# Two-layer modulated attention, gated recurrence and mixture-of-experts block

A Trainium2 kernel in raw Bass, and a series of changes to it. Each change is traced through the code, then its result is given.

The kernel runs two layers over latent and context tokens: modulation, input projections, attention, a gated recurrence, a pooling branch and routed experts. Each engine has its own instruction stream inside one block, and named semaphores order the streams. The sync engine streams weight slabs through a two-slot ring in the order of `RING`, and the tensor engine consumes them into PSUM banks. The scalar engine loads constants and computes activations, the vector engine does much of the elementwise work and of the reductions, and the pool engine does powers, memsets and the indirect scatter and gather. Helper methods count each stream's increments, so that a wait names the running total it needs.

## The inputs

The reference program's inputs, by name, type and shape:

~~~text
x: float32 [1, 256, 1024]
c: float32 [1, 1024]
ctx: float32 [1, 256, 1024]
c_ctx: float32 [1024]
w_mod: float32 [2, 1024, 6144]
b_mod: float32 [2, 6144]
norm1_g: float32 [2, 1024]
norm2_g: float32 [2, 1024]
w_in: float32 [2, 1024, 2304]
w_out: float32 [2, 1024, 1024]
hgrn_lb: float32 [2, 2, 256]
hgrn_norm_g: float32 [2, 64]
pool_w: float32 [2, 4, 64, 64]
pool_scale: float32 [2, 256]
q_norm_g: float32 [2, 64]
k_norm_g: float32 [2, 64]
router_w: float32 [1024, 16]
router_b: float32 [16]
moe_w_gate: float32 [2, 16, 1024, 512]
moe_w_up: float32 [2, 16, 1024, 512]
moe_w_down: float32 [2, 16, 512, 1024]
~~~

## The kernel

This version passes the check below. Parts that the changes do not touch are left out, as marked.

~~~python
def build(nc, T, debug=None):
    import concourse.bass as bass
    from concourse import mybir
    from concourse.alu_op_type import AluOpType as ALU
    from contextlib import ExitStack
    f32, f32r, i32, u32, u8 = mybir.dt.float32, mybir.dt.float32r, mybir.dt.int32, mybir.dt.uint32, mybir.dt.uint8
    ACT, AX = mybir.ActivationFunctionType, mybir.AxisListType.X
    P = 128
    D = T["x"].shape[-1]
    SEQ, CTX = T["x"].shape[1], T["ctx"].shape[1]
    L = T["w_mod"].shape[0]
    KD = D // P
    HD = 64
    TT = SEQ + CTX
    NT = TT // P
    NE = T["router_w"].shape[1]
    NG = 4
    EG = NE // NG
    FE = T["moe_w_gate"].shape[-1]
    KF = FE // P
    CAP = TT
    EPS = 1e-6
    LEVELS = [1, 2, 4, 8, 16, 32, 64]
    SLAB = KD * 512
    NMOD, NIN, NWO = 6 * D // 512, 5, D // 512
    NSL = NMOD + NIN + NWO
    QK = 640
    NEG = -1e30
    ctx = ExitStack()
    with ctx:
        def sb(name, shape, dt=f32):
            return ctx.enter_context(nc.sbuf_tensor(name, shape, dt))
        def sem(name):
            return ctx.enter_context(nc.semaphore(name))
# ... lines 35 to 54 left out
        with ExitStack() as turn:
            tsb = lambda name, shape, dt=f32: turn.enter_context(nc.sbuf_tensor(name, shape, dt))
# ... lines 57 to 61 left out
        PLACE = [2, 0, 1, 3]
# ... lines 63 to 65 left out
        ps = [ctx.enter_context(nc.psum_tensor(f"bank{i}", [P, 512], f32)) for i in range(8)]
        X_s = nc.dram_tensor("expert_in", [2 * TT + CAP, D], f32).ap()
        Y_s = nc.dram_tensor("expert_out", [2 * TT + CAP, D], f32).ap()
        def cut(tensor, start):
            at = [start]
            def take(n):
                at[0] += n
                return tensor[:, at[0] - n:at[0]]
            return take
# ... lines 75 to 82 left out
        KG = [take(1024), take(1024)]
        QF = [take(1024), take(1024)]
        qk_same = take(1024)
        tots = [take(1024), take(1024)]
        KP = [take(1024).rearrange("p (c t) -> p c t", c=2) for _ in range(2)]
        QP = [take(2048).rearrange("p (c a t) -> p c a t", c=2, a=2) for _ in range(2)]
# ... lines 89 to 101 left out
        PT = take(1024).rearrange("p (b k) -> p b k", b=2)
# ... lines 103 to 106 left out
        ZW = 272
        take = cut(rows[:].rearrange("p a b -> p (a b)"), 0)
        Z = [take(4 * ZW).rearrange("p (c s t) -> p c s t", c=2, s=2) for _ in range(3)]
        A_s = rows[:].rearrange("p j (h t) -> p j h t", t=P)[:, :, 0:4, :]
        gn_half_1 = arena[:, 21504:22016]
        gn_half = [arena[:, 22016:22528], rows[:].rearrange("p a b -> p (a b)")[:, 3584:4096]]
        masks_f = arena[:, 8192:8192 + len(LEVELS) * P]
        zeros = arena[:, 19456:19456 + D]
        take = cut(arena, 0)
# ... lines 116 to 131 left out
        rsq = take(NT * 10).rearrange("p (j h) -> p j h", j=NT)
        lbr = take(8).rearrange("p (l c) -> p l c", l=2)
        lbe = take(16)
        lb = take(8).rearrange("p (l c) -> p l c", l=2)
        oml = take(8).rearrange("p (l c) -> p l c", l=2)
        rsm = take(96)
        wts = take(12).rearrange("p (a i) -> p a i", a=3)
# ... lines 139 to 142 left out
        LONG_FROM = P
        UNITS = 6 * NE
        ORDER = [[2, 3, 0, 1], [3, 2, 1, 0]]
        def proj_groups(l):
            lat = range(tiles_of(l))
            return ([("cq", j) for j in lat] + [("ck", j) for j in range(NT)]
                    + [("q", 0), ("q", 1), ("f", (0, 0)), ("f", (0, 1)), ("f", (1, 0)), ("f", (1, 1))] + [("v", j) for j in range(NT)]
                    + [("b", 0), ("b", 1)] + [("g", j) for j in lat])
        def tiles_of(l):
            return NT if l == 0 else SEQ // P
        PROJ = [proj_groups(l) for l in range(L)]
        QK_NORM = [{8: 0, 11: 1, 14: 2, 16: 3}, {6: 0, 8: 1, 10: 2, 12: 3}]
        QK_TURN = [{12: 0, 15: 1, 18: 2, 21: 3}, {9: 0, 11: 1, 13: 2, 15: 3}]
        NCONST, NGAIN = 16 * 8, 8
        m_ = lambda l, a: [("m", l, s) for s in a]
        w_ = lambda k, l, a: [(k, l, s) for s in a]
        IN_ORDER = (3, 4, 0, 1, 2)
        RING = (m_(0, range(5)) + w_("i", 0, IN_ORDER) + m_(0, range(5, 11)) + w_("o", 0, range(NWO)) + m_(0, [11]) + m_(1, [0, 1, 2])
                + m_(1, range(3, 8)) + w_("i", 1, IN_ORDER) + m_(1, [8, 9]) + w_("o", 1, range(NWO)) + m_(1, [10, 11]))
        RING_LOOP = [RING.index(("m", 1, 3)), len(RING)]
        AMONG = [{5: 5, 11: 6, 17: 7, 24: 8}, {8: 8}]
        AFTER_ATTN = [9, 9]
        IN_STATES = [[10], []]
        ROUTER_MODS = [[(1, 0), (1, 1), (1, 2)], [(1, 10), (1, 11)]]
        def wanted_half(l, z, w, a):
            if l == 0:
                return z.rearrange("p (n a w) -> p n a w", a=2, w=w)[:, :, a, :]
            return z.rearrange("p (c t) -> p c t", c=2)[:, :, 0:SEQ].rearrange("p c (n a w) -> p c n a w", a=2, w=w)[:, :, :, a, :]
        def wanted_q(l, z, tot, w, a, b):
            if l == 0:
                nb = 1024 // (2 * w)
                return wanted_half(l, z, w, a), tot.rearrange("p (n a) -> p n a", a=2)[:, :, b:b + 1].broadcast_to([P, nb, w])
            nb = SEQ // (2 * w)
            t = tot.rearrange("p (c n) -> p c n", c=2)[:, :, 0:2 * nb].rearrange("p c (n a) -> p c n a", a=2)[:, :, :, b:b + 1]
            return wanted_half(l, z, w, a), t.broadcast_to([P, 2, nb, w])
        def lane(l, z, w, a):
            return z[:, :, 0:tiles_of(l) * P].rearrange("p c (n a w) -> p c n a w", a=2, w=w)[:, :, :, a, :]
        def used(key):
            return RING.index(key) + 1
        def mod_bank(l, s):
            return 6 + s % 2 if (l, s) in [(0, a) for a in range(5)] + [(1, a) for a in range(3, 8)] else 7
        def mod_free(l, s):
            m = NMOD * l + s
            return m - 1 if mod_bank(l, s) != mod_bank(*divmod(m - 1, NMOD)) else m
        PH = [2 * NT, 6 * NT]
        names = """consts ident_in lb_in x_in cond_in gains mod_ev condm wl0 wl1 slab_used mod_mm ht ht_ev sqs rstd_d rstd_p rows_d
        proj proj_a proj_d sgm kq_d qk_p qkt qkt_ev sc scmax sexp pnorm ptr pt_ev pv pv_ev
        zbuf bpool dp ymm ymix hq zeroed dg dg_ev lvcp lvup lvdn lvmm lvA kgt kgt_ev umm umask stv omm o_ev ogn rd_p otr omix wo wo_ev
        lg sig ohs posm slots_d scat xl0 xl1 xtr x_round x_rest gate silu up a_d atr a_round a_rest w_round w_rest down y_d y_a ystore moe_used
        gat comb out_s vstep astep pstep lbx lbd memz pres
        ginit repack xdone proj_x condx o_fin qk_d2 modb gnb comb_a comb_v comb_p xtr2""".split()
        S = {n: sem("s_" + n) for n in names}
        gats = [sem(f"s_gathered{i}") for i in range(NT)]
        LONG = [{n: sem(f"s_long{l}_{n}") for n in "x xT w xe gu silu a aT aTe y yh ye store".split()} for l in range(L)]
        ml = [sem(f"s_expert_slab{i}") for i in range(6)]
        class Eng:
            def __init__(self, eng):
                self.e, self.n = eng, {}
            def up(self, name, k=1):
                self.n[name] = self.n.get(name, 0) + k
                return self.n[name]
            def wait(self, name, value):
                self.e.wait_ge(S[name], value)
            def next(self, name, k=1):
                self.e.wait_ge(S[name], self.up(name, k))
            def lag(self, name, value):
                if value > 0:
                    self.e.wait_ge(S[name], value)
            def step(self, ins, name):
                ins.then_inc(S[name], 1)
                self.e.wait_ge(S[name], self.up(name))
        block = ctx.enter_context(nc.Block())
        def w_view(w, cols):
            return w[:, cols].rearrange("(p k) n -> p k n", k=KD)
        def long_lists(eng, l):
            n_max = eng.value_load(offs[0:1, NE + 2:NE + 3], min_val=0, max_val=TT)
            return eng.If(n_max > LONG_FROM)
        @block.sync
        def _(sp):
            E = Eng(sp)
            n = [0]
            def slabs(upto):
                while n[0] < upto:
                    kind, l, c = RING[n[0]]
                    width = 256 if (kind, c) == ("i", 4) else 512
                    cols = slice(512 * c, 512 * c + width)
                    if kind == "o":
                        src = T["w_out"][l][:, cols].rearrange("(k p) n -> p k n", p=P)
                    else:
                        src = w_view(T["w_mod" if kind == "m" else "w_in"][l], cols)
                    E.lag("slab_used", n[0] - 1)
                    if n[0] in (RING_LOOP[0], RING_LOOP[0] + 1):
                        E.wait("moe_used", 4 + UNITS - (2 if n[0] % 2 == 0 else 1))
                    sp.dma_start(ring[:, n[0] % 2, :].rearrange("p (k n) -> p k n", k=KD)[:, :, 0:width], src).then_inc(S[f"wl{n[0] % 2}"], 16)
                    n[0] += 1
            sp.dma_start(cond[:, 0, :], T["c"][0].rearrange("(p k) -> p k", k=KD)).then_inc(S["cond_in"], 16)
            sp.dma_start(cond[:, 1, :], T["c_ctx"].rearrange("(p k) -> p k", k=KD)).then_inc(S["cond_in"], 16)
            slabs(2)
            for a, src in enumerate((T["x"][0], T["ctx"][0])):
                sp.dma_start(x_sb[64 * a:64 * a + 64, :, :], src.rearrange("(i p) d -> p i d", p=64)).then_inc(S["x_in"], 16)
                slabs(3 + a)
            for l in range(L):
                slabs(used(("o", l, NWO - 1)))
                wg, wu, wd = T["moe_w_gate"][l], T["moe_w_up"][l], T["moe_w_down"][l]
                def expert_slab(e, m):
                    k = m // 2
                    w = (wg, wu, wd)[k]
                    kk = KF if k == 2 else KD
                    src = w[e] if isinstance(e, int) else w[bass.ds(e, 1)].rearrange("o a b -> (o a) b")
                    src = src.rearrange("(p k) n -> p (k n)", k=kk)
                    h = slice(m % 2 * (SLAB // 2), (m % 2 + 1) * (SLAB // 2))
                    sp.dma_start(raw[k][:, h], src[:, h]).then_inc(ml[m], 16)
                def expert_rows(e, u):
                    at = sp.value_load(offs[0:1, e:e + 1] if isinstance(e, int) else offs[0:1, bass.ds(e, 1)],
                                       min_val=0, max_val=2 * TT)
                    sp.dma_start(xe[:, u, :], X_s[bass.ds(at, P), :]).then_inc(S[f"xl{u}"], 16)
                if l == 0:
                    slabs(used(("m", l, 11)))
                E.wait("slab_used", used(("o", l, NWO - 1)))
                for m in range(6):
                    expert_slab(0, m)
                slabs(RING_LOOP[l])
                E.next("scat", 16 * 2 * (NT if l == 0 else SEQ // P))
                E.next("slots_d", 1)
                for u in range(2):
                    expert_rows(u, u)
                def next_expert(i, u):
                    for m in range(6):
                        sp.wait_ge(S["w_rest"], i * 12 + (UNITS * l + 6 * u + m + 1))
                        expert_slab(i * 2 + (u + 1), m)
                    sp.wait_ge(S["xtr2"], i * 2 + ((NE + 1) * l + u + 1))
                    expert_rows(i * 2 + (2 + u), u)
# ... lines 275 to 278 left out
                if l == 0:
                    slabs(RING_LOOP[0] + 2)
                E.wait("moe_used", (UNITS + 4) * (l + 1))
                E.wait("ystore", 16 * (NE * (l + 1) + 1))
# ... lines 283 to 300 left out
        def _(pool):
            E = Eng(pool)
            g = nc.gpsimd
            def powr(dst, src, l_src, sem_out):
                E.step(g.tensor_tensor(dst, src, mhalf[:, 0:src.shape[-1]] if len(src.shape) == 2 else
                                       mhalf[:, 0:src.shape[1] * src.shape[2]].rearrange("p (a b) -> p a b", a=src.shape[1]),
                                       ALU.pow), sem_out)
            E.step(g.memset(mhalf, -0.5), "pstep")
            g.memset(pool_bd[:], 0.0).then_inc(S["memz"], 1)
            g.memset(ones[:], 1.0).then_inc(S["memz"], 1)
            g.memset(zeros, 0.0).then_inc(S["memz"], 1)
            E.wait("memz", 3)
            g.dma_start(Y_s[0:P, 0:64], ones[:, 0:64]).then_inc(S["ystore"], 16)
            for l in range(L):
                nt2 = NT if l == 0 else SEQ // P
                E.next("rstd_d")
                powr(rstd[:, 0:NT], ss[:, 0:NT], None, "rstd_p")
                M = 8
                E.wait("ht", PH[l])
                for z in Z:
                    E.step(g.memset(z[:, :, :, :], 0.0), "zbuf")
                E.next("kq_d")
                powr(rsq, ssq, None, "qk_p")
                E.next("bpool", 2)
                n_ = ZW - 1
# ... lines 326 to 329 left out
                def finish(zsum, p0, c, half):
                    E.step(g.tensor_tensor(dv(p0, c), zsum[p0:p0 + 64, c, :, M - half:M - half + SEQ], ic(p0, c), ALU.mult), "pstep")
                    E.step(g.tensor_tensor(dv(p0, c), dv(p0, c), x0(p0, c), ALU.subtract), "dp")
                finish(Z[1], 0, 0, 1)
                n_ -= 2
# ... lines 335 to 369 left out
                for j in range(nt2):
                    E.next("ogn")
                    powr(rsq[:, j, 0:4], ssq[:, j, 0:4], None, "rd_p")
                E.next("rstd_d")
                powr(rstd[:, 0:nt2], ss[:, 0:nt2], None, "rstd_p")
                E.next("slots_d")
                if l == 0:
                    E.wait("ginit", 16)
                tiles = range(NT) if l == 0 else range(SEQ // P)
                for i in tiles:
                    for c in range(2):
                        g.indirect_dma_start(out=X_s, out_offset=bass.IndirectOffsetOnAxis(ap=idx[:, c, i:i + 1], axis=0),
                                             in_=rows[:, i, :], in_offset=None).then_inc(S["scat"], 16)
                with pool.Fori(0, NE) as e:
                    pool.wait_ge(S["y_a"], e + ((NE + 1) * l + 2))
# ... lines 385 to 390 left out
                for i in tiles:
                    for c in range(2):
                        g.indirect_dma_start(out=yg[:, i, c, :], out_offset=None, in_=Y_s[0:2 * TT, :],
                                             in_offset=bass.IndirectOffsetOnAxis(ap=idx[:, c, i:i + 1], axis=0)
                                             ).then_inc(gats[i], 16)
# ... lines 396 to 403 left out
        def _(pe):
            E = Eng(pe)
            mm, tr = nc.tensor.matmul, nc.tensor.transpose
            n = [0]
            def slab_in(key):
                assert RING[n[0]] == key
                s = n[0] % 2
                pe.wait_ge(S[f"wl{s}"], 16 * (n[0] // 2 + 1))
                n[0] += 1
                return ring[:, s, :].rearrange("p (k n) -> p k n", k=KD)
            def rows_transposed(i):
                for kk in range(2):
                    g_ = E.n.get("ht", 0)
                    E.lag("ht_ev", g_ - 1)
                    for k in range(4):
                        last = tr(ps[2 + g_ % 2][:, k * P:(k + 1) * P], rows[:, i, 4 * kk + k::KD], ident[:])
                    last.then_inc(S["ht"], 1)
                    E.up("ht")
            def mod_slab(l, s):
                if (l, s) in ((0, 0), (1, 4)):
                    E.next("condm")
                E.lag("mod_ev", mod_free(l, s))
                w = slab_in(("m", l, s))
                for k in range(KD):
                    last = mm(ps[mod_bank(l, s)][:], cmix[:, k, :], w[:, k, :], start=(k == 0), stop=(k == KD - 1))
                last.then_inc(S["slab_used"], 1)
            for l in range(L):
                nt2 = NT if l == 0 else SEQ // P
                for s in (range(5) if l == 0 else [7]):
                    mod_slab(l, s)
                if l == 0:
                    E.wait("ident_in", 16)
                for i in range(NT):
                    E.next("rows_d")
                    rows_transposed(i)
                E.wait("ht_ev", E.n["ht"])
                pg = [0]
                def proj(out, k, lhsT, rhs):
                    return mm(out, lhsT, rhs, start=(k == 0), stop=(k == KD - 1))
                def group():
                    b = 4 + E.n.get("proj", 0) % 4
                    E.lag("proj_d", E.n.get("proj", 0) - 3)
                    E.up("proj")
                    return ps[b]
                def qk_turned(j):
                    E.next("qk_d2")
                    g_ = E.n.get("qkt", 0)
                    E.lag("qkt_ev", g_ - 1)
                    for c in range(4 if j < nt2 else 0):
                        tr(ps[g_ % 2][:, c * P:(c + 1) * P], qkr[:, j % 2, c * P:(c + 1) * P], ident[:])
                    tr(ps[2 + g_ % 2][:, 0:P], qkr[:, j % 2, 4 * P:5 * P], ident[:]).then_inc(S["qkt"], 1)
                    E.up("qkt")
                E.wait("mod_ev", NMOD * l + (5 if l == 0 else 8))
                if l == 0:
                    E.wait("consts", NCONST)
                    E.wait("memz", 3)
                gi = 0
                for s in IN_ORDER:
                    tc, tk = [((0, 128, 256, 384), None), ((0, 128), (256, 512)), ((256, 384), (0, 256)),
                              ((), (0, 512)), ((), (0, 256))][s]
                    w = slab_in(("i", l, s))
                    jobs = [(c, None) for c in tc] + [(None, j) for j in (range(NT if s in (1, 4) else nt2) if tk else ())]
                    nq = nt2 * P if s == 2 else TT
                    for c, j in jobs:
                        b = group()
                        for k in range(KD):
                            if j is None:
                                nn = nt2 * P if s == 0 and c < 256 else nq
                                last = proj(b[:, 0:nn], k, w[:, k, c:c + 128], actT[:, k, 0:nn])
# ... lines 473 to 475 left out
                        if (c, j) == jobs[-1]:
                            pe.wait_ge(S["proj"], E.n["proj"])
                            pe.sem_inc(S["slab_used"], 1)
                        if gi in QK_TURN[l]:
                            qk_turned(QK_TURN[l][gi])
# ... lines 481 to 484 left out
                def scores(u):
                    j, h = units[u]
                    a = 64 * (h // 4)
                    g_ = E.n.get("sc", 0)
                    E.lag("sexp", g_ - 2)
                    keys = slice(0, TT) if j < SEQ // P else slice(SEQ, TT)
                    nk = keys.stop - keys.start
                    mm(ps[g_ % 3][:, 0:nk], qT[a:a + 64, h % 4, j * P:(j + 1) * P], kT[a:a + 64, keys],
                       start=True, stop=True).then_inc(S["sc"], 1)
                    E.up("sc")
                def values(u):
                    j, h = units[u]
                    kt = range(NT) if j < SEQ // P else range(SEQ // P, NT)
                    E.next("pnorm")
                    g_ = E.n.get("ptr", 0)
                    E.lag("pt_ev", g_ - 1)
                    for m, _ in enumerate(kt):
                        last = tr(ps[3 + g_ % 2][:, m * P:(m + 1) * P], Pb[:, g_ % 4, m * P:(m + 1) * P], ident[:])
                    last.then_inc(S["ptr"], 1)
                    E.up("ptr")
                    return g_, kt
                def outv(u, g_, kt):
                    j, h = units[u]
                    E.next("pt_ev")
                    E.lag("pv_ev", g_ - 1)
                    for m, t_ in enumerate(kt):
                        last = mm(ps[5 + g_ % 2][0:64, 0:P], qkv[:, t_, QK + 64 * (h // 4):QK + 64 * (h // 4) + 64],
                                  PT[:, g_ % 2, m * P:(m + 1) * P], start=(m == 0), stop=(m == len(kt) - 1))
                    last.then_inc(S["pv"], 1)
                    E.up("pv")
# ... lines 515 to 526 left out
                E.wait("pv_ev", E.n["pv"])
                E.wait("mod_ev", NMOD * l + max(AMONG[l].values()) + 1)
                E.next("dp", 4)
                for c in range(2):
# ... lines 531 to 539 left out
                for v, w in enumerate(LEVELS):
# ... lines 541 to 543 left out
                    if v == 1:
                        E.next("dg_ev")
                        E.wait("mod_ev", NMOD * l + AFTER_ATTN[l] + 1)
                    for j in range(nt2):
                        E.lag("lvA", E.n.get("lvmm", 0) + 1 - 2 * nt2)
# ... lines 549 to 602 left out
                def logits(i):
                    E.wait("ht_ev", E.n["ht"] - 2 * (nt2 - 1 - i) if i == nt2 - 1 else E.n["ht"] - 2)
                    for k in range(KD):
                        last = mm(ps[4][:, i * NE:(i + 1) * NE], actT[:, k, i * P:(i + 1) * P], rw[:, k, :],
                                  start=(k == 0), stop=(k == KD - 1))
                    return last
# ... lines 609 to 629 left out
                def x_transposed(u, h):
                    for k in range(4 * h, 4 * h + 4):
                        last = tr(ps[X0 + h][:, (k % 4) * P:(k % 4 + 1) * P], xe[:, u, k::KD], ident[:])
                    last.then_inc(S["xtr2" if h else "xtr"], 1)
# ... lines 634 to 636 left out
                def half_slab(i, u, m, banks, act2, kk):
                    pe.wait_ge(S["w_rest"], i * 12 + (UNITS * l + 6 * u + m + 1))
                    w = split[:, PLACE[(6 * u + m) % 4]].rearrange("p a (k n) -> p a k n", k=kk // 2)
                    for h, bank in enumerate(banks):
                        for k in range(kk // 2):
                            ka = m % 2 * (kk // 2) + k
                            for a, b in ((0, 0), (0, 1), (1, 0)):
                                last = mm(ps[bank][:], act2[:, a, ka, :], w[:, b, k, 512 * h:512 * h + 512],
                                          start=(ka == 0 and a + b == 0), stop=(ka == kk - 1 and a == 1))
                    last.then_inc(S["moe_used"], 1)
                with pe.Fori(0, NE // 2) as i:
                    for u in range(2):
# ... lines 649 to 657 left out
                        for k in range(KF):
                            last = tr(ps[AB][:, k * P:(k + 1) * P], act_e[:, k::KF], ident[:])
                        last.then_inc(S["atr"], 1)
                        x_transposed(1 - u, 1)
# ... lines 662 to 669 left out
                with long_lists(pe, l):
# ... lines 671 to 673 left out
                    with pe.Fori(0, NE) as e:
                        for j in range(nj):
                            pe.wait_ge(O["x"], e * (16 * nj) + 16 * (j + 1))
                            for k in range(KD):
                                last = tr(ps[X0 + k // 4][:, (k % 4) * P:(k % 4 + 1) * P], xe[:, 0, k::KD], ident[:])
                            last.then_inc(O["xT"], 1)
                            pe.wait_ge(O["xe"], e * (2 * nj) + 2 * (j + 1))
# ... lines 681 to 686 left out
                            for k in range(KF):
                                last = tr(ps[AB][:, k * P:(k + 1) * P], act_e[:, k::KF], ident[:])
                            last.then_inc(O["aT"], 1)
                            pe.wait_ge(O["aTe"], e * nj + (j + 1))
# ... lines 691 to 696 left out
                if l == 0:
                    E.wait("mod_ev", NMOD + 3)
                    for s in range(3, 7):
                        mod_slab(1, s)
        @block.scalar
        def _(act):
            E = Eng(act)
            A = nc.scalar.activation
            def copy(o, i):
                return A(o, i, ACT.Copy)
            def bias(l, a, b):
                act.dma_start(mod[:, a:b, :].rearrange("p a n -> p (a n)"),
                              T["b_mod"][l:l + 1, a * D:b * D].broadcast_to([P, (b - a) * D])).then_inc(S["modb"], 16)
            def norm_gain(l, name, halves=(0, 1)):
                for h in halves:
                    dst = gn_half_1 if (name, h) == ("norm1_g", 1) else gn_half[h]
                    act.dma_start(dst, T[name][l:l + 1, 512 * h:512 * h + 512].broadcast_to([P, 512])).then_inc(S["gnb"], 16)
            def gains(l):
                act.dma_start(gain_qk[:, 0, :], T["q_norm_g"][l:l + 1, :].broadcast_to([P, HD])).then_inc(S["gains"], 16)
                act.dma_start(gain_qk[:, 1, :], T["k_norm_g"][l:l + 1, :].broadcast_to([P, HD])).then_inc(S["gains"], 16)
                act.dma_start(gain_o[:], T["hgrn_norm_g"][l:l + 1, :].broadcast_to([P, HD])).then_inc(S["gains"], 16)
                for gi in range(4):
                    a = 64 * (gi % 2)
                    act.dma_start(pool_bd[a:a + 64, gi // 2, a:a + 64], T["pool_w"][l, gi]).then_inc(S["gains"], 16)
                act.dma_start(pool_sc[:], T["pool_scale_cols"][l]).then_inc(S["gains"], 16)
            E.wait("cond_in", 32)
            E.step(A(cond[:], cond[:], ACT.Silu), "condx")
            for l_ in range(2):
                act.dma_start(lbr[:, l_, :], T["hgrn_lb_cols"][l_]).then_inc(S["lb_in"], 16)
            bias(0, 0, 2)
            E.next("lbd")
            E.step(A(lbe[:, 0:8], lbe[:, 0:8], ACT.Exp), "lbx")
            E.wait("wl0", 32)
            act.dma_start(gn[:, 0, :], T["norm1_g"][0:1, :].broadcast_to([P, D])).then_inc(S["modb"], 16)
            E.wait("x_in", 32)
            act.dma_start(ident[:], T["k_ident"]).then_inc(S["ident_in"], 16)
            def head_constants():
                bias(0, 2, 6)
                act.dma_start(before[:], T["k_before"]).then_inc(S["consts"], 16)
                act.dma_start(headsep[:], T["k_headsep"]).then_inc(S["consts"], 16)
                act.dma_start(masks_f, T["k_masks"].rearrange("p a b -> p (a b)")).then_inc(S["consts"], 16)
                act.dma_start(rope[:], T["k_rope"]).then_inc(S["consts"], 16)
                act.dma_start(invcnt[:], T["k_invcnt"]).then_inc(S["consts"], 16)
                act.dma_start(rw[:], T["router_w"].rearrange("(p k) e -> p k e", k=KD)).then_inc(S["consts"], 16)
                act.dma_start(rb[:], T["router_b"].rearrange("(a e) -> a e", a=1).broadcast_to([P, NE])).then_inc(S["consts"], 16)
                act.dma_start(rconst, T["k_router"]).then_inc(S["consts"], 16)
                E.wait("memz", 3)
                gains(0)
            for l in range(L):
                nt2 = NT if l == 0 else SEQ // P
                E.wait("x_in", 32)
                def squares(tiles, ts, jb):
                    for i in range(tiles):
                        if l:
                            E.wait("comb_p" if i % 2 else "comb", i // 2 + 1)
                        E.step(A(jb, x_sb[:, ts[i], :], ACT.Square, accum_out=ss[:, i:i + 1]), "sqs")
                squares(NT, range(NT), junk2 if l else junk[:, 0, :])
                if l == 0:
                    E.wait("mod_ev", 1)
                    head_constants()
                def ht_evac(n, mixed):
                    for _ in range(n):
                        for kk in range(2):
                            g_ = E.n.get("ht", 0)
                            i = htile[0]
                            E.next("ht")
                            if mixed:
                                dst = actT[:].rearrange("p k (s t) -> p (k s) t", s=2)[:, 8 * kk:8 * kk + 8, 64 * i:64 * i + 64]
                                src = ps[2 + g_ % 2][:].rearrange("p (a t) -> p a t", t=64)
                            else:
                                dst = actT[:, 4 * kk:4 * kk + 4, i * P:(i + 1) * P]
                                src = ps[2 + g_ % 2][:].rearrange("p (a t) -> p a t", t=P)
                            E.step(copy(dst, src), "ht_ev")
                        htile[0] += 1
                htile = [0]
                if l:
                    bias(1, 5, 6)
                ht_evac(NT, True)
                norm_gain(l, "norm2_g")
                if l == 0:
                    act.dma_start(X_s[2 * TT:2 * TT + CAP, :].rearrange("(a p) d -> p a d", p=P),
                                  zeros.unsqueeze(1).broadcast_to([P, CAP // P, D])).then_inc(S["ginit"], 16)
                def qk_out(j):
                    g_ = E.n.get("qkt", 0)
                    E.next("qkt")
                    if j < nt2:
                        E.step(copy(qT[:, :, j * P:(j + 1) * P], ps[g_ % 2][:].rearrange("p (c t) -> p c t", c=4)), "astep")
                    E.step(copy(kT[:, j * P:(j + 1) * P], ps[2 + g_ % 2][:, 0:P]), "qkt_ev")
                for gi, (kind, a) in enumerate(PROJ[l]):
                    g_ = E.n.get("proj", 0)
                    b = ps[4 + g_ % 4]
                    E.next("proj")
# ... lines 789 to 812 left out
                for u in range(len(units) + 2):
                    if u < len(units):
# ... lines 815 to 818 left out
                        E.lag("ptr", g_ - 3)
                        E.step(A(Pb[:, g_ % 4, 0:nk], ps[g_ % 3][:, 0:nk], ACT.Exp, bias=nmx[:, u:u + 1], scale=HD ** -0.5,
                                 accum_out=rsum[:, u:u + 1]), "sexp")
                    if u >= 2:
# ... lines 823 to 860 left out
                for i in range(nt2):
                    E.next("xdone")
                    E.step(A(junk2, x_sb[:, (i if l == 0 else 2 * i), :], ACT.Square, accum_out=ss[:, i:i + 1]), "sqs")
                htile = [0]
                ht_evac(nt2, False)
# ... lines 866 to 871 left out
                def w_rounded(i, u, m):
                    act.wait_ge(ml[m], i * 32 + 16 * (b16 + u + 1))
                    act.wait_ge(S["moe_used"], i * 12 + ((UNITS + 4) * l + 6 * u + m + 1))
                    copy(split[:, PLACE[(6 * u + m) % 4], 0, :], raw[m // 2][:, m % 2 * (SLAB // 2):(m % 2 + 1) * (SLAB // 2)]
                         ).then_inc(S["w_round"], 1)
                def x_rounded(i, u, h):
                    act.wait_ge(S["xtr2" if h else "xtr"], i * 2 + (b17 + u + 1))
                    copy(xs[:, 0, 4 * h:4 * h + 4, :], ps[X0 + h][:].rearrange("p (k s) -> p k s", k=4)).then_inc(S["x_round"], 1)
# ... lines 880 to 895 left out
                w_rounded(0, 0, 0)
                E.wait("slab_used", RING_LOOP[l] - 1)
                w_rounded(0, 0, 1)
                for h in range(2):
                    x_rounded(0, 0, h)
                E.wait("slab_used", RING_LOOP[l])
                w_rounded(0, 0, 2)
                act.sem_inc(S["y_a"], 1)
                E.wait("scat", 16 * 2 * (NT if l == 0 else NT + SEQ // P))
                if l == 0:
                    bias(1, 2, 5)
                    E.wait("gnb", 48)
                    norm_gain(1, "norm1_g", (1,))
                    gains(1)
                with act.Fori(0, NE // 2 - 1) as i:
                    for u in range(2):
# ... lines 912 to 924 left out
        def _(dve):
            E = Eng(dve)
            v = nc.vector
            def st(ins):
                E.step(ins, "vstep")
            def tt(o, a, b, op, name="vstep"):
                E.step(v.tensor_tensor(o, a, b, op), name)
            def conditioning(a, c, name="vstep"):
                E.step(v.tensor_copy(cmix[:, :, 64 * a:64 * a + 64], cond[:, c, :].unsqueeze(2).broadcast_to([P, KD, 64])), name)
            def mod_out(l, s):
                seg, half = s // 2, s % 2
                biases = {(0, 0): 2, (0, 4): 3, (1, 0): 4, (1, 4): 5, (1, 10): 6}
                if (l, s) in biases:
                    E.wait("modb", 16 * biases[l, s])
                if (l, s) in ((1, 2), (1, 3)):
                    E.wait("gnb", 16 * (s + 1))
                if s == 8:
                    E.wait("gnb", 32 + 64 * l)
                E.wait("slab_used", used(("m", l, s)))
                dst = mod[:, seg, 512 * half:512 * half + 512]
                tt(dst, ps[mod_bank(l, s)][:], dst, ALU.add, "mod_ev")
                if seg in (1, 4):
                    gain = gn[:, 0, 512 * half:512 * half + 512] if (l, seg) == (0, 1) else \
                        gn_half_1 if (l, s) == (1, 3) else gn_half[half]
                    st(v.scalar_tensor_tensor(out=dst, in0=dst, scalar=1.0, in1=gain, op0=ALU.add, op1=ALU.mult))
                if (l, s) == (1, 3):
                    conditioning(1, 0, "condm")
            E.next("condx")
            conditioning(0, 0)
            conditioning(1, 1, "condm")
            E.wait("lb_in", 32)
            tt(lbe[:, 8:12], lbr[:, 0, :], lbr[:, 1, :], ALU.max)
            tt(lbe[:, 0:4], lbr[:, 0, :], lbe[:, 8:12], ALU.subtract)
            tt(lbe[:, 4:8], lbr[:, 1, :], lbe[:, 8:12], ALU.subtract, "lbd")
            E.next("lbx")
            tt(lbe[:, 8:12], lbe[:, 0:4], lbe[:, 4:8], ALU.add)
            st(v.reciprocal(lbe[:, 12:16], lbe[:, 8:12]))
            tt(lbe[:, 0:4], lbe[:, 0:4], lbe[:, 12:16], ALU.mult)
            tt(lbe[:, 4:8], lbe[:, 4:8], lbe[:, 12:16], ALU.mult)
            tt(lb[:, 0, :], lbe[:, 0:4], lbe[:, 0:4], ALU.subtract)
            tt(lb[:, 1, :], lbe[:, 0:4], lbe[:, 4:8], ALU.add)
            tt(lb[:, 1, :], lb[:, 1, :], lbe[:, 0:4], ALU.subtract)
            st(v.tensor_scalar(lb[:], lb[:], 1e-30, None, ALU.max))
            st(v.tensor_scalar(oml[:], lb[:], -1.0, 1.0, ALU.mult, ALU.add))
            for l in range(L):
                nt2 = NT if l == 0 else SEQ // P
                if l == 0:
                    for s in range(4):
                        mod_out(0, s)
                def norm_rows(n, ts, seg):
                    E.next("sqs", n)
                    E.step(v.tensor_scalar(ss[:, 0:n], ss[:, 0:n], 1.0 / D, EPS, ALU.mult, ALU.add), "rstd_d")
                    E.next("rstd_p")
                    for i in range(n):
                        st(v.scalar_tensor_tensor(out=rows[:, i, :], in0=x_sb[:, ts[i], :], scalar=rstd[:, i:i + 1],
                                                  in1=mod[:, seg + 1, :], op0=ALU.mult, op1=ALU.mult))
                        tt(rows[:, i, :], rows[:, i, :], mod[:, seg, :], ALU.add, "rows_d")
                norm_rows(NT, range(NT), 0)
                if l == 0:
                    E.wait("consts", NCONST)
                    st(v.tensor_copy(masks[:].rearrange("p a b -> p (a b)"), masks_f))
                mod_out(l, 4 if l == 0 else 7)
                E.wait("gains", 16 * NGAIN * (l + 1))
                def qk_stats():
                    tt(sqk, qkv[:, :, 0:QK], qkv[:, :, 0:QK], ALU.mult)
                    st(v.tensor_reduce(ssq, sqk.rearrange("p j (h d) -> p j h d", d=HD), AX, ALU.add))
                    E.step(v.tensor_scalar(ssq, ssq, 1.0 / HD, EPS, ALU.mult, ALU.add), "kq_d")
                def qk_made(j):
                    qk = qkv[:, j, 0:QK].rearrange("p (h d) -> p h d", d=HD)
                    tt(qk, qk, rsq[:, j, :].unsqueeze(2).broadcast_to([P, 10, HD]), ALU.mult)
# ... lines 995 to 1016 left out
                for gi, (kind, a) in enumerate(PROJ[l]):
# ... lines 1018 to 1024 left out
                    elif kind == "f":
                        d, c = a
                        E.next("sgm")
                        o_ = oml[:, l, 2 * d + c:2 * d + c + 1]
                        l_ = lb[:, l, 2 * d + c:2 * d + c + 1]
                        fs, ks = f_t[d][:, c * 512:(c + 1) * 512], KG[d][:, c * 512:(c + 1) * 512]
                        st(v.tensor_scalar(fs, fs, o_, l_, ALU.mult, ALU.add))
                        E.step(v.tensor_scalar(ks, ks, o_, None, ALU.mult), "proj_d")
                    elif kind == "g":
                        E.next("sgm")
# ... lines 1035 to 1051 left out
                def mixcols(k, a, j):
                    o = actT[a:a + 64, k, :]
                    if l == 0:
                        return o.rearrange("p (i s t) -> p i s t", i=4, s=2)[:, 2 * (j % 2):2 * (j % 2) + 2, j // 2, :]
                    return o[:, j * P:(j + 1) * P]
                units = [(j, h) for j in range(nt2) for h in range(8)]
                for u in range(len(units) + 3):
                    if u < len(units):
# ... lines 1060 to 1063 left out
                        st(v.reduce_max(mx[:, u:u + 1], ps[g_ % 3][:, 0:nk], AX))
                        E.step(v.tensor_scalar(nmx[:, u:u + 1], mx[:, u:u + 1], -HD ** -0.5, None, ALU.mult), "scmax")
                    if 1 <= u <= len(units):
                        j, h = units[u - 1]
                        nk = TT if j < SEQ // P else CTX
                        g_ = E.n.get("sexp", 0)
                        E.next("sexp")
                        st(v.reciprocal(rinv[:, u - 1:u], rsum[:, u - 1:u]))
                        E.step(v.tensor_scalar(Pb[:, g_ % 4, 0:nk], Pb[:, g_ % 4, 0:nk], rinv[:, u - 1:u], None, ALU.mult), "pnorm")
                    if u - 1 in AMONG[l]:
                        mod_out(l, AMONG[l][u - 1])
# ... lines 1075 to 1156 left out
                R = cut(rtmp, 0)
# ... lines 1158 to 1167 left out
                def first_max(dst, src, groups, n, top, tmp, red):
                    st(v.tensor_reduce(top, r3(src, n), AX, ALU.max))
                    tt(r3(tmp, n), r3(src, n), bc(top, groups, n), ALU.is_equal)
                    tt(r3(tmp, n), r3(tmp, n), rconst[:, 0:n].unsqueeze(1).broadcast_to([P, groups, n]) if n == NE else
                       rconst[:, NE - n:NE].unsqueeze(1).broadcast_to([P, groups, n]), ALU.mult)
                    st(v.tensor_reduce(red, r3(tmp, n), AX, ALU.max))
                    tt(r3(dst, n), r3(tmp, n), bc(red, groups, n), ALU.is_equal)
# ... lines 1175 to 1218 left out
                def w_rest(i, u, m):
                    dve.wait_ge(S["w_round"], i * 12 + (UNITS * l + 6 * u + m + 1))
                    pl = PLACE[(6 * u + m) % 4]
                    v.tensor_tensor(split[:, pl, 1, :], raw[m // 2][:, m % 2 * (SLAB // 2):(m % 2 + 1) * (SLAB // 2)],
                                    split[:, pl, 0, :].bitcast(f32), ALU.subtract).then_inc(S["w_rest"], 1)
                def x_rest(i, u, h):
                    dve.wait_ge(S["x_round"], i * 4 + (2 * b17 + 2 * u + h + 1))
                    v.tensor_tensor(xs[:, 1, 4 * h:4 * h + 4, :], ps[X0 + h][:].rearrange("p (k s) -> p k s", k=4),
                                    xs[:, 0, 4 * h:4 * h + 4, :].bitcast(f32), ALU.subtract).then_inc(S["x_rest"], 1)
                def expert_dve(i, u, more):
                    for m in (3, 4, 5):
# ... lines 1230 to 1235 left out
                    v.tensor_tensor(acs[:, 1], ps[AB][:].rearrange("p (k s) -> p k s", k=KF), acs[:, 0].bitcast(f32),
                                    ALU.subtract).then_inc(S["a_rest"], 1)
                    x_rest(i, u + 1, 1)
                    if more:
# ... lines 1240 to 1303 left out
def kernel(**inputs):
# ... lines 1305 to 1316 left out
    for name, a in named.items():
        a = _np.ascontiguousarray(a)
        arrays["in_" + name] = a
        T[name] = nc.dram_tensor("in_" + name, a.shape, _mybir.dt.from_np(a.dtype), kind="ExternalInput").ap()
    T["out"] = nc.dram_tensor("out_latent", inputs["x"].shape, _mybir.dt.float32, kind="ExternalOutput").ap()
# ... lines 1322 to 1325 left out
~~~

## The check

Each version is built for the chip and then run in the instruction-level simulator with its race detector on. The run must end, and the outputs must be finite and agree with the reference within bounds. A version can fail by a data race (a PSUM bank conflict among them), a semaphore race, a deadlock, NaN or inf, wrong values, a read of memory that it has not written, or a refusal by the build. The simulator fills memory that was never written with NaN and refuses most reads of bytes that still belong to an earlier tile.

## Change 1, to the kernel above

~~~diff
--- before.py
+++ after.py
@@ -153,7 +153,7 @@
         PROJ = [proj_groups(l) for l in range(L)]
         QK_NORM = [{8: 0, 11: 1, 14: 2, 16: 3}, {6: 0, 8: 1, 10: 2, 12: 3}]
         QK_TURN = [{12: 0, 15: 1, 18: 2, 21: 3}, {9: 0, 11: 1, 13: 2, 15: 3}]
-        NCONST, NGAIN = 16 * 8, 8
+        NCONST, NGAIN = 16 * 10, 8
         m_ = lambda l, a: [("m", l, s) for s in a]
         w_ = lambda k, l, a: [(k, l, s) for s in a]
         IN_ORDER = (3, 4, 0, 1, 2)
@@ -185,7 +185,7 @@
             m = NMOD * l + s
             return m - 1 if mod_bank(l, s) != mod_bank(*divmod(m - 1, NMOD)) else m
         PH = [2 * NT, 6 * NT]
-        names = """consts ident_in lb_in x_in cond_in gains mod_ev condm wl0 wl1 slab_used mod_mm ht ht_ev sqs rstd_d rstd_p rows_d
+        names = """consts ident_in x_in cond_in gains mod_ev condm wl0 wl1 slab_used mod_mm ht ht_ev sqs rstd_d rstd_p rows_d
         proj proj_a proj_d sgm kq_d qk_p qkt qkt_ev sc scmax sexp pnorm ptr pt_ev pv pv_ev
         zbuf bpool dp ymm ymix hq zeroed dg dg_ev lvcp lvup lvdn lvmm lvA kgt kgt_ev umm umask stv omm o_ev ogn rd_p otr omix wo wo_ev
         lg sig ohs posm slots_d scat xl0 xl1 xtr x_round x_rest gate silu up a_d atr a_round a_rest w_round w_rest down y_d y_a ystore moe_used
@@ -240,7 +240,6 @@
             slabs(2)
             for a, src in enumerate((T["x"][0], T["ctx"][0])):
                 sp.dma_start(x_sb[64 * a:64 * a + 64, :, :], src.rearrange("(i p) d -> p i d", p=64)).then_inc(S["x_in"], 16)
-                slabs(3 + a)
             for l in range(L):
                 slabs(used(("o", l, NWO - 1)))
                 wg, wu, wd = T["moe_w_gate"][l], T["moe_w_up"][l], T["moe_w_down"][l]
@@ -454,9 +453,6 @@
                     tr(ps[2 + g_ % 2][:, 0:P], qkr[:, j % 2, 4 * P:5 * P], ident[:]).then_inc(S["qkt"], 1)
                     E.up("qkt")
                 E.wait("mod_ev", NMOD * l + (5 if l == 0 else 8))
-                if l == 0:
-                    E.wait("consts", NCONST)
-                    E.wait("memz", 3)
                 gi = 0
                 for s in IN_ORDER:
                     tc, tk = [((0, 128, 256, 384), None), ((0, 128), (256, 512)), ((256, 384), (0, 256)),
@@ -721,14 +717,10 @@
                 act.dma_start(pool_sc[:], T["pool_scale_cols"][l]).then_inc(S["gains"], 16)
             E.wait("cond_in", 32)
             E.step(A(cond[:], cond[:], ACT.Silu), "condx")
-            for l_ in range(2):
-                act.dma_start(lbr[:, l_, :], T["hgrn_lb_cols"][l_]).then_inc(S["lb_in"], 16)
             bias(0, 0, 2)
-            E.next("lbd")
-            E.step(A(lbe[:, 0:8], lbe[:, 0:8], ACT.Exp), "lbx")
-            E.wait("wl0", 32)
             act.dma_start(gn[:, 0, :], T["norm1_g"][0:1, :].broadcast_to([P, D])).then_inc(S["modb"], 16)
             E.wait("x_in", 32)
+            E.wait("wl0", 32)
             act.dma_start(ident[:], T["k_ident"]).then_inc(S["ident_in"], 16)
             def head_constants():
                 bias(0, 2, 6)
@@ -740,6 +732,8 @@
                 act.dma_start(rw[:], T["router_w"].rearrange("(p k) e -> p k e", k=KD)).then_inc(S["consts"], 16)
                 act.dma_start(rb[:], T["router_b"].rearrange("(a e) -> a e", a=1).broadcast_to([P, NE])).then_inc(S["consts"], 16)
                 act.dma_start(rconst, T["k_router"]).then_inc(S["consts"], 16)
+                for l_ in range(2):
+                    act.dma_start(lbr[:, l_, :], T["hgrn_lb_cols"][l_]).then_inc(S["consts"], 16)
                 E.wait("memz", 3)
                 gains(0)
             for l in range(L):
@@ -776,6 +770,8 @@
                 if l == 0:
                     act.dma_start(X_s[2 * TT:2 * TT + CAP, :].rearrange("(a p) d -> p a d", p=P),
                                   zeros.unsqueeze(1).broadcast_to([P, CAP // P, D])).then_inc(S["ginit"], 16)
+                    E.next("lbd")
+                    E.step(A(lbe[:, 0:8], lbe[:, 0:8], ACT.Exp), "lbx")
                 def qk_out(j):
                     g_ = E.n.get("qkt", 0)
                     E.next("qkt")
@@ -952,20 +948,22 @@
             E.next("condx")
             conditioning(0, 0)
             conditioning(1, 1, "condm")
-            E.wait("lb_in", 32)
-            tt(lbe[:, 8:12], lbr[:, 0, :], lbr[:, 1, :], ALU.max)
-            tt(lbe[:, 0:4], lbr[:, 0, :], lbe[:, 8:12], ALU.subtract)
-            tt(lbe[:, 4:8], lbr[:, 1, :], lbe[:, 8:12], ALU.subtract, "lbd")
-            E.next("lbx")
-            tt(lbe[:, 8:12], lbe[:, 0:4], lbe[:, 4:8], ALU.add)
-            st(v.reciprocal(lbe[:, 12:16], lbe[:, 8:12]))
-            tt(lbe[:, 0:4], lbe[:, 0:4], lbe[:, 12:16], ALU.mult)
-            tt(lbe[:, 4:8], lbe[:, 4:8], lbe[:, 12:16], ALU.mult)
-            tt(lb[:, 0, :], lbe[:, 0:4], lbe[:, 0:4], ALU.subtract)
-            tt(lb[:, 1, :], lbe[:, 0:4], lbe[:, 4:8], ALU.add)
-            tt(lb[:, 1, :], lb[:, 1, :], lbe[:, 0:4], ALU.subtract)
-            st(v.tensor_scalar(lb[:], lb[:], 1e-30, None, ALU.max))
-            st(v.tensor_scalar(oml[:], lb[:], -1.0, 1.0, ALU.mult, ALU.add))
+            def head_dve():
+                E.wait("consts", NCONST)
+                st(v.tensor_copy(masks[:].rearrange("p a b -> p (a b)"), masks_f))
+                tt(lbe[:, 8:12], lbr[:, 0, :], lbr[:, 1, :], ALU.max)
+                tt(lbe[:, 0:4], lbr[:, 0, :], lbe[:, 8:12], ALU.subtract)
+                tt(lbe[:, 4:8], lbr[:, 1, :], lbe[:, 8:12], ALU.subtract, "lbd")
+                E.next("lbx")
+                tt(lbe[:, 8:12], lbe[:, 0:4], lbe[:, 4:8], ALU.add)
+                st(v.reciprocal(lbe[:, 12:16], lbe[:, 8:12]))
+                tt(lbe[:, 0:4], lbe[:, 0:4], lbe[:, 12:16], ALU.mult)
+                tt(lbe[:, 4:8], lbe[:, 4:8], lbe[:, 12:16], ALU.mult)
+                tt(lb[:, 0, :], lbe[:, 0:4], lbe[:, 0:4], ALU.subtract)
+                tt(lb[:, 1, :], lbe[:, 0:4], lbe[:, 4:8], ALU.add)
+                tt(lb[:, 1, :], lb[:, 1, :], lbe[:, 0:4], ALU.subtract)
+                st(v.tensor_scalar(lb[:], lb[:], 1e-30, None, ALU.max))
+                st(v.tensor_scalar(oml[:], lb[:], -1.0, 1.0, ALU.mult, ALU.add))
             for l in range(L):
                 nt2 = NT if l == 0 else SEQ // P
                 if l == 0:
@@ -981,8 +979,7 @@
                         tt(rows[:, i, :], rows[:, i, :], mod[:, seg, :], ALU.add, "rows_d")
                 norm_rows(NT, range(NT), 0)
                 if l == 0:
-                    E.wait("consts", NCONST)
-                    st(v.tensor_copy(masks[:].rearrange("p a b -> p (a b)"), masks_f))
+                    head_dve()
                 mod_out(l, 4 if l == 0 else 7)
                 E.wait("gains", 16 * NGAIN * (l + 1))
                 def qk_stats():
~~~

The change moves the `lbr` load onto `consts` and its arithmetic into `head_dve`, moves the `Exp` after `ht_evac`, and drops some prefetch calls and the tensor engine's `consts` and `memz` waits. Two things are to be checked: whether the constants and memsets are ordered before the tensor engine reads them, and whether the `lbd` and `lbx` exchange completes without a cycle of waits.

The ten DMAs in `head_constants` add 160 to `consts`, which equals `NCONST`, and `head_dve` waits for it. On the vector engine `head_dve` precedes `mod_out(l, 4 if l == 0 else 7)`, the fifth addition to `mod_ev`. The tensor engine waits for `mod_ev` at 5 before its projections, so every constant has landed. The pool engine passes `E.wait("memz", 3)` before `powr` steps `rstd_p`, and `norm_rows` needs `rstd_p` ahead of `head_dve`. The memsets are therefore ordered as well.

The vector engine increments `lbd` and stops at `E.next("lbx")`. The scalar engine reaches `E.next("lbd")` after `ht_evac(NT, True)`, which takes `ht` from the transposes. Those need `ident_in`, `rows_d` and five `mod_slab` calls, the last asking for `mod_ev` at 3.

Before `head_dve` begins, `norm_rows` has given every `rows_d` and `mod_ev` stands at 4. The `consts` DMAs need `mod_ev` only at 1. So `Exp` runs, `lbx` arrives and the fifth `mod_out` follows. No wait closes on itself.

Verdict: it passes the check.

Result: the version passed the check.

## Change 2, on top of change 1

~~~diff
--- before.py
+++ after.py
@@ -453,6 +453,9 @@
                     tr(ps[2 + g_ % 2][:, 0:P], qkr[:, j % 2, 4 * P:5 * P], ident[:]).then_inc(S["qkt"], 1)
                     E.up("qkt")
                 E.wait("mod_ev", NMOD * l + (5 if l == 0 else 8))
+                if l == 0:
+                    E.wait("consts", NCONST)
+                    E.wait("memz", 3)
                 gi = 0
                 for s in IN_ORDER:
                     tc, tk = [((0, 128, 256, 384), None), ((0, 128), (256, 512)), ((256, 384), (0, 256)),
~~~

The change puts back the tensor engine's first-layer waits on `consts` at `NCONST` and on `memz` at 3, just after its `mod_ev` wait. Two things are to be checked: whether the increments of `consts` and `memz` add up to the awaited values, and whether every instruction that makes them can issue without work that the tensor engine does after these waits.

Eight loads of constants and two of `lbr` in `head_constants` each add 16 to `consts`: 160, equal to `NCONST` at `16 * 10`. The memsets of `pool_bd`, `ones` and `zeros` each add 1 to `memz`: 3. Both totals equal the awaited values, so each wait needs all of its increments and no smaller set meets it.

The memsets stand at the head of the pool engine's stream, behind only its own `pstep`. The scalar engine issues the ten DMAs after `x_in`, `wl0` at 32, the squares and `mod_ev` at 1. `wl0` at 32 takes the third slab, which the sync engine loads once `slab_used` is 1, and `mod_ev` at 1 comes from the first `mod_out(0, s)`. Both rest on the first `mod_slab`, which precedes the new waits.

The wait for `mod_ev` at 5 also follows `head_dve`, which has itself waited for 160, and `norm_rows`, whose `rstd_p` comes after the pool engine's `E.wait("memz", 3)`. The new waits find both counts complete and hold nothing back.

Verdict: it passes the check.

Result: the version passed the check.

## Change 3, to the kernel above

~~~diff
--- before.py
+++ after.py
@@ -432,7 +432,8 @@
                 for s in (range(5) if l == 0 else [7]):
                     mod_slab(l, s)
                 if l == 0:
-                    E.wait("ident_in", 16)
+                    E.wait("consts", NCONST)
+                    E.wait("memz", 3)
                 for i in range(NT):
                     E.next("rows_d")
                     rows_transposed(i)
~~~

The change replaces the tensor engine's `ident_in` wait before the first `rows_transposed` with waits on `consts` at `NCONST` and `memz` at 3. Two things are to be checked: whether the `consts` DMAs and the memsets can finish without the transposes these waits hold back, and whether the load of `ident` is ordered before the first transpose that reads it.

The eight DMAs of `head_constants` add 128, exactly `NCONST`. The scalar engine issues them after `lbd`, `wl0` at 32, `x_in`, the squares and `mod_ev` at 1. `lbd` comes from the vector engine's `lbr` arithmetic, `wl0` at 32 needs `slab_used` at 1, and `mod_ev` at 1 needs the first `mod_out(0, s)`. From the tensor engine these take the first `mod_slab`, which precedes the new waits. `ht_evac`, which needs transposes, comes after `head_constants`. The memsets follow only the pool engine's own `pstep`. Both counts fill without a transpose.

The scalar engine issues the `ident` load before the eight, and issue order alone would prove nothing. The Trainium skill's page "DMA: Bandwidth & Descriptors" states that a DMA's increment lands only after every earlier write from that SDMA engine.

The `rw` load has 128 as its slowest dimension on both sides, so it uses all 16 engines, and `consts` at 128 needs all 16 of its increments. Each follows its engine's share of `ident`, so `ident` is complete before the first transpose.

Verdict: it passes the check.

Result: the version passed the check.

## Change 4, on top of change 2

~~~diff
--- before.py
+++ after.py
@@ -153,7 +153,7 @@
         PROJ = [proj_groups(l) for l in range(L)]
         QK_NORM = [{8: 0, 11: 1, 14: 2, 16: 3}, {6: 0, 8: 1, 10: 2, 12: 3}]
         QK_TURN = [{12: 0, 15: 1, 18: 2, 21: 3}, {9: 0, 11: 1, 13: 2, 15: 3}]
-        NCONST, NGAIN = 16 * 10, 8
+        NCONST, NGAIN = 16 * 11, 8
         m_ = lambda l, a: [("m", l, s) for s in a]
         w_ = lambda k, l, a: [(k, l, s) for s in a]
         IN_ORDER = (3, 4, 0, 1, 2)
~~~

The change raises `NCONST` from `16 * 10` to `16 * 11` and alters no DMA or wait otherwise. Two things are to be checked: whether the DMAs that increment `consts` together reach the new `NCONST`, and whether the waits on it in `head_dve` and on the tensor engine hold back nothing that those DMAs need in order to issue.

`head_constants` issues ten DMAs that carry `.then_inc(S["consts"], 16)`: `before`, `headsep`, `masks_f`, `rope`, `invcnt`, `rw`, `rb`, `rconst` and the two loads of `lbr`. It is called once, under `if l == 0`, so the sum is 160. `NCONST` is now 176, and the count ends 16 short of it.

The ten issue behind `mod_ev` at 1, which the first `mod_out(0, s)` supplies ahead of `head_dve`. The waits hold none of them back, so all ten land and `consts` rests at 160.

The vector engine finishes four `mod_out` calls and `norm_rows`, then stops in `head_dve` at `E.wait("consts", NCONST)`, before the `masks` copy. `lbd` comes after that copy and stays 0, so the scalar engine halts before `Exp`. `mod_ev` stays at 4, because the fifth `mod_out` follows `head_dve`, and the tensor engine halts at its wait for 5, short of its own `consts` wait. The pool engine waits for `kq_d`, which the vector engine's `qk_stats` would step later. Every other engine waits for one that cannot move.

Verdict: it deadlocks.

Result: the version deadlocked.

~~~text
DeadlockException: Deadlock detected!
simulate(): machine quiescent with 11 timeline(s) still parked — deadlock:
  The program has branches, so an instruction said to be still to come may never run.
  Core 0: DVE is stuck at I-5399 (TensorCopy, kernel.py:956): s_consts (Sem100) is 160 and must be >= 176. Everything found on this core that adds to it has run; ACT I-3996 (DMACopy, kernel.py:739) is the last in program order.
  Core 0: PE is stuck at I-1198 (EventSemaphore, just before kernel.py:441): s_mod_ev (Sem105) is 4 and must be >= 5. DVE I-5428 (TensorTensor, kernel.py:930) would add 1, but comes 15 instructions after I-5399, where DVE is stuck; 19 more instructions would add to it.
[cut]
~~~
